# A change to a kernel

A Trainium2 kernel in raw Bass. Each change is traced through the code before it is run; then its result is given, and at the end why.

## The inputs

From the reference program:

~~~python
D_MODEL = 1024
BATCH = 1
SEQ = 256
DEPTH = 2
N_MIXERS = 2
ALPHA = (2 * DEPTH) ** 0.25
BETA = (8 * DEPTH) ** -0.25
CHUNK = 64
LN_EPS = 1e-5
NEG_BIG = -1e30
GLA_HEADS = 4
GLA_DK = D_MODEL // 2
GLA_DV = D_MODEL
GLA_RANK = 16
GLA_TEMP = 16.0
GLA_IN = 2 * GLA_DK + 2 * GLA_DV + GLA_RANK
MLSTM_HEADS = 4
MLSTM_DH = D_MODEL // MLSTM_HEADS
CONV_W = 4
MLSTM_IN = 4 * D_MODEL + 2 * MLSTM_HEADS
N_EXPERTS = 16
N_GROUPS = 4
TOP_K = 2
D_FF = D_MODEL // 2
N_GLA_LAYERS = (DEPTH + 1) // 2
N_MLSTM_LAYERS = DEPTH // 2
HEAD_DIM = 64
A_Q_HEADS = 8
A_KV_HEADS = 2
B_GROUPS = ((128, 1), (512, 4), (2048, 16))
B_HEADS = 4
N_B = len(B_GROUPS)
D_FF_2 = 4 * D_MODEL
GRID_W = 64
ROPE_THETA = 10000.0
Q_BLOCK = 128
EPS = 1e-6
A_Q_W = A_Q_HEADS * HEAD_DIM
A_KV_W = A_KV_HEADS * HEAD_DIM
B_W = B_HEADS * HEAD_DIM
IN_SIZES = [A_Q_W, A_KV_W, A_KV_W] + [B_W] * (3 * N_B) + [D_MODEL, D_MODEL]
IN_W = sum(IN_SIZES)
IN_SPLITS = [int(v) for v in np.cumsum(IN_SIZES)[:-1]]
def setup_inputs(seed=0):
    out = dict(first_inputs(seed))
    for name, value in second_inputs(seed + 1).items():
        if name != "x":
            out[name + "_2"] = value
    return out
def setup_inputs(seed=0):
    import zlib
    import numpy as np
    out = dict(_drawn_inputs(seed))
    spreads = {}
    factors = {'gla_b_gate': 2.864,
     'gla_norm_g': 4.01,
     'mlstm_conv_b': 8.0,
     'mlstm_norm_g': 5.806,
     'g_mix_2': 4.83,
     'q_norm_a_2': 8.0,
     'k_norm_a_2': 8.0,
     'q_norm_b_2': 8.0,
     'k_norm_b_2': 8.0}
    for name, (base, spread) in spreads.items():
        noise = np.random.default_rng([zlib.crc32(name.encode()), seed]).standard_normal(out[name].shape)
        drawn = base * np.exp(spread * noise) if base else spread * noise
        out[name] = __import__('jax').numpy.asarray(drawn.astype(out[name].dtype))
    for name, factor in factors.items():
        out[name] = (out[name] * factor).astype(out[name].dtype)
    return out
~~~

## The kernel

This version passes the check below. Parts that the changes do not touch are left out, as marked.

~~~python
import concourse.bass as bass
from concourse import mybir
from contextlib import ExitStack
import numpy as np
F32 = mybir.dt.float32
F32R = mybir.dt.float32r
I32 = mybir.dt.int32
ALU = mybir.AluOpType
ACT = mybir.ActivationFunctionType
AX = mybir.AxisListType
MUL, ADD, SUB, MAX, MIN, NOP = ALU.mult, ALU.add, ALU.subtract, ALU.max, ALU.min, ALU.bypass
ALPHA = float(4 ** 0.25)
# ... lines 13 to 18 left out
    def wait_ge(self, sem, n):
        if sem is not None and self.met.get(id(sem), 0) < n:
            self.e.wait_ge(sem, n)
            self.met[id(sem)] = n
# ... lines 23 to 33 left out
class Feed:
# ... lines 35 to 38 left out
        self.at, self.u, self.units, self.splits, self.late = 0, 0, [], [], []
    def step(self):
        kind, c, half = self.events[self.at]
# ... lines 42 to 52 left out
    def unit(self, early=True):
        u, out = self.u, []
        self.u += 1
        while self.at < len(self.events):
            if len(self.units) > u:
                if not early or (len(self.splits) >= NC and self.splits[len(self.splits) - NC] >= u):
                    break
                if self.events[self.at][1] in self.stops or len(self.units) > u + NC:
                    break
            out += self.step()
        return u, out
# ... lines 64 to 71 left out
    def some_late(self, n):
        out, self.late = self.late[:n], self.late[n:]
        return out
# ... lines 75 to 86 left out
def walk_b(nb, kt, halved=False, staggered=False):
# ... lines 88 to 112 left out
    place, before, turn, uses = [], [], [], {}
# ... lines 114 to 122 left out
def run_a(name, mt, kt, feed, tick=None):
    for what, n, i in walk_a(mt, kt):
# ... lines 125 to 133 left out
def run_b(name, nb, kt, feed, tick=None, half=None, last=None, halved=False, staggered=False, after=None):
    us = []
    for what, n, x in walk_b(nb, kt, halved, staggered):
        if what == "half" and half:
            yield from half()
        elif what == "unit":
            u, split = feed.unit(n)
            us.append(u)
            yield from split
        elif what == "mm":
            yield (name, n, x, tuple(us))
            us.clear()
# ... lines 146 to 153 left out
class Side:
# ... lines 155 to 163 left out
                self.parts.pop(0)
        return out
    def drain(self):
        out = []
# ... lines 168 to 173 stand in the diff
    feed.late = [(x, n) for x, n in feed.late if x == "lo"]
    yield ("ln_stats",)
    if not turned:
        for t in range(2):
            yield ("ln_x", t, 0)
# ... lines 179 to 190 stand in the diff
    def tick():
        at[0] += 1
        return [("route", at[0] - 4)] if at[0] in (4, 5) else []
    return tick
def walk_gla(feed):
    for g in range(4):
        yield ("xs", g)
# ... lines 198 to 233 left out
def walk_moe(feed, key):
# ... lines 235 to 288 left out
    for p in range(9):
        for s in range(6):
            if (p == 8 and s < 4) or (p == 0 and s > 3):
                continue
            us = []
# ... lines 294 to 377 left out
def walk_rms(feed, sums, first):
    yield from (("sum_row", k) for k in sums[1:])
    yield from (("sum_turn", k) for k in sums)
    yield ("rms",)
# ... lines 382 to 392 stand in the diff
def sums_up(sums):
    yield from (("sum_up", k) for k in sums)
    yield from (("sum_row", k) for k in sums[:1])
def walk_attention(feed, sums):
    turns, pending, pairs = [], [], []
    def rope(n):
# ... lines 399 to 403 left out
        turns.append([LAG, n])
        pending.append(n)
# ... lines 406 to 433 left out
    for job in with_turns("qkv", run_b("qkv", 6, 8, feed, lambda: side.advance(2))):
        yield job
        if job[0] == "qkv_out" and job[2] == 1:
            side.parts.append(rope(job[1]))
    side.parts.append(attention())
# ... lines 439 to 443 left out
    side.parts.append(spread(0))
# ... lines 445 to 449 left out
    yield [("spread_diag", which)]
    yield [("spread", which, 0)]
    yield [("spread", which, 1)]
# ... lines 453 to 462 stand in the diff
            for w in range(2):
                u, split = feed.unit()
                yield from split
                yield ("down", i - 1, w, u)
    us = []
    for _ in range(2):
        u, split = feed.unit(False)
        us.append(u)
        yield from split
    for t in range(2):
        for n in range(2):
            yield ("last", t, n, tuple(us))
# ... lines 475 to 477 left out
def two_block_kernel(nc, D, out, small):
    ctx = ExitStack()
    with ctx:
        def sb(name, shape, dt=F32):
            return ctx.enter_context(nc.sbuf_tensor(name, shape, dt))
        count, at, S = {}, {}, {}
# ... lines 484 to 487 left out
        def to(kind, *name):
            count[kind] = count.get(kind, 0) + 1
            if name:
                at[name] = (signal(kind), count[kind])
            return signal(kind), 1
# ... lines 493 to 497 left out
        def after(*name):
            return at.get(name, (None, 0)) if rehearsing[0] else at[name]
        def also(name, other):
            at[name] = after(*other)
        rehearsing = [True]
        bank = {}
        PS = [ctx.enter_context(nc.psum_tensor(f"ps{i}", [128, 512], F32)) for i in range(8)]
        cst = sb("cst", [128, small["cst"][1]])
        vec = sb("vec", [128, small["vec"][1]])
        C = {n: cst[:, o:o + w] for n, (o, w) in small["cst"][0].items()}
        VE = {n: vec[:, o:o + w] for n, (o, w) in small["vec"][0].items()}
        ident = C["ident"]
# ... lines 510 to 515 left out
        F = sb("F", [128, 8, 256])
# ... lines 517 to 519 left out
        TH = T2[:, 0:2048].rearrange("p (k i) -> p k i", k=8)
        TL = T2[:, 2048:4096].rearrange("p (k i) -> p k i", k=8)
        ACC = sb("ACC", [128, 2048])
        FLAG = sb("FLAG", [1, 2], I32)
        ADA = sb("ADA", [128, 2, 48])
# ... lines 525 to 551 left out
        place, before, turn, uses = places(chunks, [s for i in range(2) for s in small["spare"][i]])
# ... lines 553 to 601 left out
        class moe_mem:
# ... lines 603 to 613 left out
            GS = tiny("m_gs8", 8)
# ... lines 615 to 630 left out
        class block_mem:
# ... lines 632 to 647 left out
            XN = ar(8192, 2, 1024)
# ... lines 649 to 657 left out
        LN_XN = ar(13312, 2, 1024)
        def norm_mem(q):
            return VE["ln_g"][:, 8 * q:8 * q + 8], VE["ln_b"][:, 8 * q:8 * q + 8], (moe_mem.GB if q % 2 else LNG)
        def sum_mem(key):
            layer, blk = key
            return ar(10240 + 512 * (blk % 2), 512) if layer or blk == 2 else moe_mem.GR
        def tensor_program(e):
# ... lines 665 to 667 left out
            def mm(o, l, r, a, z):
                return e.matmul(o, l, r, start=a, stop=z, skip_group_check=True)
            def take(*name):
                b = bank[name] = free.pop(0)
                if b in freed:
                    w.wait_ge(*after(*freed.pop(b)))
                return PS[b]
            def give(b, *name):
                b = bank[b]
                freed[b] = name
                free.append(b)
            def unit(u):
                c, half, n = plan.units[u]
                if n is None:
                    w.wait_ge(*loaded(c, half))
                    return raw[place[c]][:, 1024 * half:1024 * half + 1024], None
                w.wait_ge(*after("lo", n))
                return hi[n % NC], lo[n % NC]
            def block_a(name, job, kt, xs, th, tl, freed_by, x=None):
# ... lines 687 to 694 left out
                for k in range(kt):
                    if k % 2 == 0:
                        w.wait_ge(*after(*xs[k // 2]))
# ... lines 698 to 704 left out
                if m % per == per - 1:
                    ins.then_inc(*to("unit", "used", u))
# ... lines 707 to 712 left out
            def block_b(name, job, kt, xs, th, tl, freed_by, ordered=False):
                n, gs, us = job
# ... lines 715 to 718 left out
                got = []
                for u in us:
                    got.append(unit(u))
                for t in range(2):
# ... lines 723 to 727 left out
                    for g, u, (h, l) in zip(gs, us, got):
                        w.wait_ge(*after(*xs[g]))
                        for j in range(2):
                            k, c = 2 * g + j, slice(512 * j, 512 * j + 512)
                            mm(o, rows(th, k), h[:, c], k == 0, False)
                            mm(o, rows(th, k), l[:, c], False, False)
                            ins = mm(o, rows(tl, k), h[:, c], False, k == kt - 1)
                        if t:
                            ins.then_inc(*to("unit", "used", u))
                    if t == 0 and ends:
                        ins.then_inc(*to("tile", name, n, 0))
                if ends:
                    also((name, n, 1), ("used", us[-1]))
                    for t in range(2):
                        give((name, n, t), *freed_by, n, t)
            def turn_four(p, src, g, *name):
                for t in range(2):
                    for k in range(2):
                        ins = e.transpose(p[:, 256 * k + 128 * t:256 * k + 128 * t + 128],
                                          src[:, t, 128 * (2 * g + k):128 * (2 * g + k) + 128], ident)
                ins.then_inc(*to("tile", *name))
            def ada_sum(key):
                p = take("sum_up", key)
                acc = ACCS[(1 + key[1]) % 3 if key[0] else 0]
                w.wait_ge(*after("ada_sum", key))
                for j in range(4):
                    ins = mm(p[32 * j:32 * j + 32, :], C["ones"][:, 0:32], acc[:, 512 * j:512 * j + 512], True, True)
                ins.then_inc(*to("tile", "sum_up", key))
                give(("sum_up", key), "sum_row", key)
            def sum_turn(key):
                p = take("sum_turn", key)
                w.wait_ge(*after("sum_row", key))
                for j in range(4):
                    ins = e.transpose(p[:, 128 * j:128 * j + 128], sum_mem(key)[:, 128 * j:128 * j + 128], ident)
                ins.then_inc(*to("tile", "sum_turn", key))
                give(("sum_turn", key), "sum_out", key)
            def layer_norm(q, turned):
                for what, *a in walk_ln(feed, turned):
                    if what == "ln_turn":
                        g = a[0]
                        p = take("ln_turn", q, g)
# ... lines 769 to 775 stand in the diff
                    w.wait_ge(*after("cst"))
                    w.wait_ge(*after("route_w", i))
                    mm(p[:, 0:256], C["ones"], moe_mem.RG, True, True).then_inc(*to("tile", "route", i))
                    give(("route", i), "route_sum", i)
            def turn_heads(i, g, YN):
# ... lines 781 to 783 left out
                turn_four(p, YN, g, "heads", i, g)
                give(("heads", i, g), "heads_lo", i, g)
            def gla():
                m = gla_mem
                xs = [("xs", g) for g in range(4)]
                heads = [("heads_lo", 0, g) for g in range(4)]
                for what, *a in walk_gla(feed):
                    if what == "qk":
                        block_a("qk", a, 8, xs, TH, TL, ("qk_out", a[0]))
                    elif what == "v":
                        block_b("v", a, 8, xs, TH, TL, ("v_out",))
                    elif what == "r":
                        block_b("r", a, 8, xs, TH, TL, ("r_out",))
                    elif what == "o":
                        block_b("o0", a, 8, heads, TH, TL, ("o_out", 0))
# ... lines 799 to 863 left out
            def moe(i):
# ... lines 865 to 872 left out
                for what, *a in walk_moe(feed, (0, i)):
# ... lines 874 to 946 left out
                    elif what == "up":
                        x, n, half, us = a
# ... lines 949 to 951 left out
                        got = [unit(u)[0] for u in us]
# ... lines 953 to 973 left out
                    elif what == "down":
                        x, n, us = a
                        p = take("down", i, x, n)
                        got = [unit(u)[0] for u in us]
# ... lines 978 to 1049 left out
            def mlstm():
                m = mlstm_mem
                xs = [("ln_split", 1, g) for g in range(4)]
                heads = [("heads_lo", 1, g) for g in range(4)]
                causal, one = C["tri3"][:, 0:128], C["ones"][:, 0:1]
                for what, *a in walk_mlstm(feed):
# ... lines 1056 to 1065 left out
                    elif what == "g_rows":
                        p = take("g_rows")
                        mg = VE["mgate"].rearrange("p (k e) -> p k e", k=8)
                        w.wait_ge(*after("ln_split", 1, 3))
# ... lines 1070 to 1121 left out
                    elif what == "values":
# ... lines 1123 to 1138 left out
                        for h in (2 * hp, 2 * hp + 1):
                            o, v = p[:, 256 * (h % 2):256 * (h % 2) + 256], slice(256 * h, 256 * h + 256)
# ... lines 1141 to 1152 left out
                        turn_heads(1, a[0], m.YN)
            def modulate(l, blk, sums, first):
                src = block_mem.XN
                for what, *a in walk_rms(feed, sums, first):
                    if what == "sum_turn":
                        sum_turn(a[0])
                    elif what == "rms_turn":
                        g = a[0]
                        p = take("rms_turn", l, blk, g)
# ... lines 1162 to 1168 stand in the diff
                for j in range(4):
                    ins = mm(p[:, 128 * j:128 * j + 128], C["ones"], block_mem.DG[which][:, 4 * n + j, :], True, True)
                ins.then_inc(*to("tile", "spread", l, which, n))
                give(("spread", l, which, n), "spread_out", l, which, n)
            def attention(l, sums):
                m = block_mem
                xs = [("rms_split", l, 0, g) for g in range(4)]
# ... lines 1176 to 1180 left out
                for what, *a in walk_attention(feed, sums):
                    if what == "qkv":
                        block_b(f"qkv{l}", a, 8, xs, TH, TL, ("qkv_out", l), True)
                    elif what == "gate":
                        block_a(f"gate{l}", a, 8, xs, TH, TL, ("gate_out", l, a[0]))
# ... lines 1186 to 1190 left out
                    elif what == "o":
                        block_b(f"o_{l}", a, 8, [("mixed", l, g) for g in range(4)], TH, TL, ("x_mid", l))
# ... lines 1193 to 1234 left out
                    elif what == "value":
# ... lines 1236 to 1260 left out
                        also(("value", l, two[0]), ("value", l, two[1]))
# ... lines 1262 to 1267 left out
            def feed_forward(l, sums):
                m = block_mem
                def down(i, x, t, n, h, lw):
# ... lines 1271 to 1273 left out
                    mm(o, rh, lw[:, HALF[n]], False, False)
                    return mm(o, rl, h[:, HALF[n]], False, k == 31)
                for t in range(2):
                    for n in range(2):
# ... lines 1278 to 1298 stand in the diff
                        h, lw = unit(u)
                        w.wait_ge(*after("square_lo", l, i))
                        for n in range(2):
                            for t in range(2):
                                ins = down(i, x, t, n, h, lw)
                        ins.then_inc(*to("unit", "used", u))
                        also(("ff_down", l, i), ("used", u))
                    elif what == "last":
                        t, n, us = a
                        got = [unit(u) for u in us]
                        w.wait_ge(*after("square_lo", l, 15))
                        for x in range(2):
                            ins = down(15, x, t, n, *got[x])
                        if (t, n) == (1, 1):
                            ins.then_inc(*to("unit", "used", us[0]))
                            also(("used", us[1]), ("used", us[0]))
                            also(("ff_last", l, t, n), ("used", us[0]))
# ... lines 1316 to 1328 left out
            feed.some_late(1)
# ... lines 1330 to 1334 left out
        def scalar_program(e):
            w = Waits(e)
            feed = Feed(chunks, stops)
            def hi_part(n):
# ... lines 1339 to 1341 left out
                if n >= NC:
                    w.wait_ge(*after("used", plan.splits[n - NC]))
# ... lines 1344 to 1346 left out
                            w.wait_ge(*after(*done))
                e.activation(hi[n % NC][:, :], raw[place[c]][:, 1024 * half:1024 * half + 1024],
                             ACT.Copy).then_inc(*to("hi", "hi", n))
# ... lines 1350 to 1364 stand in the diff
                w.wait_ge(*after(kind + "_col", *name, 2 * g + 1))
                e.activation(TH[:, two, :], F[:, two, :], ACT.Copy).then_inc(*to("column", kind + "_hi", *name, g))
            rs, nb = tiny("ln_rs", 2), tiny("ln_nb", 2)
            def layer_norm(q, turned):
                gain, shift, _ = norm_mem(q)
                for what, *a in walk_ln(feed, turned):
                    if what == "hi":
                        hi_part(a[0])
                    elif what == "ln_rows":
                        w.wait_ge(*after("ln_shift", q))
                        for n in range(2):
# ... lines 1376 to 1383 stand in the diff
                w.wait_ge(*after("norm_scale", i))
                for t in range(2):
                    for h in (2 * hp, 2 * hp + 1):
                        x = 4 * t + h
                        p = PS[bank[f"values{i}", t, hp]][:, 256 * (h % 2):256 * (h % 2) + 256]
                        ins = e.activation(YN[:, t, 256 * h:256 * h + 256], p, ACT.Identity, scale=rs[:, x:x + 1],
                                           bias=nb[:, x:x + 1])
                    ins.then_inc(*to("row", "normed", i, hp, t))
            def turn_heads(i, g):
                p = PS[bank["heads", i, g]]
                w.wait_ge(*after("heads", i, g))
                for k in range(2):
                    kt = 2 * g + k
                    ins = e.activation(TH[:, kt, :], p[:, 256 * k:256 * k + 256], ACT.Copy,
                                       scale=halfg[:, 8 * i + kt:8 * i + kt + 1])
                ins.then_inc(*to("column", "heads_hi", i, g))
            def gla():
                m = gla_mem
                for what, *a in walk_gla(feed):
                    if what == "hi":
                        hi_part(a[0])
                    elif what == "xs":
                        two = slice(2 * a[0], 2 * a[0] + 2)
                        w.wait_ge(*after("x_t", a[0] // 2))
                        e.activation(TH[:, two, :], F[:, two, :], ACT.Copy).then_inc(*to("column", "xs_hi", a[0]))
# ... lines 1409 to 1412 left out
                    elif what == "constants":
                        w.wait_ge(*after("vec"))
                        e.activation(tiny("c_th", 8), VE["c"], ACT.Tanh, scale=0.5).then_inc(*to("func", "c_tanh"))
                        w.wait_ge(*after("cst"))
                        e.activation(IDR[:, :], ident, ACT.Copy).then_inc(*to("func", "ident_r"))
# ... lines 1418 to 1421 left out
                    elif what == "soft":
                        w.wait_ge(*last("func"))
                        e.activation(m.LA, m.LA, ACT.Exp, scale=-1.0).then_inc(*to("func"))
                        w.wait_ge(*last("func"))
                        e.activation(m.LA, m.LA, ACT.Ln, bias=1.0).then_inc(*to("func", "log1p"))
# ... lines 1427 to 1438 left out
                    elif what == "q_e":
                        w.wait_ge(*after("q_e"))
                        e.activation(m.E1, m.BT, ACT.Exp, scale=-1.0).then_inc(*to("func", "e_minus"))
                    elif what == "qk_out":
# ... lines 1443 to 1445 left out
                        e.activation(dst, PS[bank["qk", n]][:, :].rearrange("p (h i) -> p h i", h=2), ACT.Copy,
                                     scale=128 ** -0.5 if n < 2 else 1.0).then_inc(*to("tile_out", "qk_out", n))
# ... lines 1448 to 1453 left out
                    elif what == "r_out":
                        n, t = a
                        w.wait_ge(*after("r", n, t))
                        e.activation(m.SR[:, t, HALF[n]], PS[bank["r", n, t]][:, :], ACT.Tanh,
                                     scale=0.5).then_inc(*to("func", "r_tanh", n, t))
# ... lines 1459 to 1462 left out
            def moe(i):
                m = moe_mem
                gain, shift, _ = norm_mem(2 * i)
                for what, *a in walk_moe(feed, (0, i)):
                    if what == "hi":
                        hi_part(a[0])
                    elif what == "ln_turn":
                        g = a[0]
                        w.wait_ge(*after("ln_turn", 2 * i, g))
                        e.activation(F[:, 2 * g:2 * g + 2, :], PS[bank["ln_turn", 2 * i, g]][:, :].rearrange("p (k i) -> p k i", k=2),
                                     ACT.Copy).then_inc(*to("column", "ln_col", 2 * i, g))
                    elif what == "rows":
# ... lines 1475 to 1477 left out
                        e.activation(x, x, ACT.Identity, scale=rs[:, t:t + 1],
                                     bias=nb[:, t:t + 1]).then_inc(*to("row", "ln_row", 2 * i, t, n))
                    elif what == "sum_row":
                        sum_row(a[0])
                    elif what == "x_hi":
                        n = a[0]
                        for t in range(2):
                            w.wait_ge(*after("ln_row", 2 * i, t, n))
                            e.activation(m.XH[:, t, HALF[n]], X[:, t, HALF[n]], ACT.Copy).then_inc(*to("func", "x_hi", i, t, n))
                    elif what == "affinity":
                        w.wait_ge(*after("logits", i))
                        e.activation(m.aff, m.aff, ACT.Tanh, scale=0.5).then_inc(*to("tile_out", "affinity", i))
# ... lines 1490 to 1509 left out
                    elif what == "silu":
# ... lines 1511 to 1514 left out
                        e.activation(m.TT, PS[bank["up", i, x, 0]][:, :], ACT.Tanh, scale=0.5).then_inc(*to("func", "tanh", i, x))
# ... lines 1516 to 1522 left out
                    elif what == "y":
                        x, n = a
                        w.wait_ge(*after("down", i, x, n))
                        w.wait_ge(*after("gain", i, x))
# ... lines 1527 to 1531 left out
                        e.activation(m.YH[:, HALF[n]], PS[bank["down", i, x, n]][:, :], ACT.Copy,
                                     scale=m.GS[:, x:x + 1]).then_inc(*to("tile_out", "y_hi", i, x, n))
# ... lines 1534 to 1540 left out
            def full_scalar(i):
# ... lines 1542 to 1544 left out
                for k in range(8):
                    v.wait_ge(*after("f_turn", i, k))
                    e.activation(F[:, k, :], PS[spare[k % 4]][:, 0:256], ACT.Copy).then_inc(*to(f"full_func{i}", "f_xt", i, k))
# ... lines 1548 to 1555 left out
            def mlstm():
                m = mlstm_mem
                cw, cb = VE["conv_w"].rearrange("p (j m) -> p j m", j=4), VE["conv_b"]
                for what, *a in walk_mlstm(feed):
                    if what == "hi":
                        hi_part(a[0])
                    elif what == "g_rows":
                        w.wait_ge(*after("g_rows"))
                        e.activation(m.RO[1][0:8, :], PS[bank["g_rows",]][0:8, 0:256], ACT.Identity,
                                     bias=VE["mbias"][0:8, :]).then_inc(*to("tile_out", "g_row"))
                    elif what == "log_f" and a[0] == 0:
                        w.wait_ge(*after("f_abs"))
                        e.activation(m.th, m.th, ACT.Tanh, scale=0.5).then_inc(*to("func", "f_tanh"))
                    elif what == "max_cols":
                        w.wait_ge(*after("max_col"))
                        e.activation(em, em, ACT.Exp, scale=-1.0).then_inc(*to("func", "e_m"))
                    elif what == "p_exp":
                        w.wait_ge(*after("p_logit", 1))
                        e.activation(m.PT, m.PT, ACT.Exp, scale=-1.0).then_inc(*to("func", "p_exp"))
# ... lines 1575 to 1579 left out
                    elif what == "qk_out":
                        n = a[0]
                        w.wait_ge(*after("qk1", n))
                        for x in range(2):
                            mt = 2 * n + x
                            ins = e.activation(m.CV[:, mt, :], PS[bank["qk1", n]][:, 256 * x:256 * x + 256], ACT.Identity,
                                               scale=cw[:, 3, mt:mt + 1], bias=cb[:, mt:mt + 1])
# ... lines 1587 to 1590 left out
                        e.activation(m.TQ[:, n % 2, :].rearrange("p (i j) -> p i j", i=2), m.CV[:, 2 * n:2 * n + 2, :],
                                     ACT.Tanh, scale=0.5).then_inc(*to("func", "conv_tanh", n))
                    elif what == "og_out":
# ... lines 1594 to 1596 left out
                        e.activation(m.SO[:, t, HALF[n]], PS[bank["og", n, t]][:, :], ACT.Tanh,
                                     scale=0.5).then_inc(*to("tile_out", "og_out", n, t))
# ... lines 1599 to 1608 left out
            def modulate(l, blk, sums, first):
                m = block_mem
                scg, rs = tiny("b_scg", 8), tiny("b_rs", 2)
                shift = ADA[:, l, 24:32] if blk else ADA[:, l, 0:8]
                for what, *a in walk_rms(feed, sums, first):
# ... lines 1614 to 1617 left out
                    elif what == "rms":
                        w.wait_ge(*after("rms", l, blk))
                        for n in range(2):
                            e.activation(m.XN[:, 1, HALF[n]], X[:, 1, HALF[n]], ACT.Copy,
# ... lines 1622 to 1629 stand in the diff
                for what, *a in walk_attention(feed, sums):
                    if what == "hi":
                        hi_part(a[0])
                    elif what == "qkv_out":
# ... lines 1634 to 1658 left out
                    elif what == "gate_out":
# ... lines 1660 to 1663 left out
                        e.activation(m.GA[:, 2 * n:2 * n + 2, :], PS[bank[f"gate{l}", n]][:, :].rearrange("p (k i) -> p k i", k=2),
                                     ACT.Tanh, scale=0.5).then_inc(*to("tile_out", "gate_out", l, n))
                    elif what == "score":
                        for j in (2 * a[0], 2 * a[0] + 1):
# ... lines 1668 to 1672 left out
                            for k in range(of):
# ... lines 1674 to 1678 left out
                                for q in range(2):
                                    o = m.PB[jj % 8][:, q, :]
                                    src = PS[bank["score", l, j]][:, 256 * q:256 * q + 256] if g is None else o
# ... lines 1682 to 1704 left out
                    elif what == "ba_out":
                        n = a[0]
                        w.wait_ge(*after("mix", l, n))
                        e.activation(TH[:, 2 * n:2 * n + 2, :], m.GA[:, 8 + 2 * n:10 + 2 * n, :], ACT.Copy,
                                     scale=0.5).then_inc(*to("column", "mixed_hi", l, n))
# ... lines 1710 to 1722 left out
            def feed_forward(l, sums):
                m = block_mem
                for what, *a in walk_ff(feed, sums):
                    if what == "hi":
                        hi_part(a[0])
                    elif what == "up_out":
                        i = a[0]
                        w.wait_ge(*after("ff_up", l, i))
                        if i > 1:
                            w.wait_ge(*after("square_lo", l, i - 2))
                        e.activation(m.RR[i % 2], PS[bank["ff_up", l, i]][:, :], ACT.Relu).then_inc(*to("tile_out", "relu", l, i))
# ... lines 1734 to 1760 left out
        def vector_program(e):
# ... lines 1762 to 1764 left out
            def ts(o, a, s1, s2, op0, op1):
                return e.tensor_scalar(o, a, s1, s2, op0=op0, op1=op1)
# ... lines 1767 to 1773 left out
            def ada_step(c):
                _, _, layer, blk, k = chunks[c]
# ... lines 1776 to 1778 left out
                if k == 0:
# ... lines 1780 to 1787 left out
                    ts(acc, r, cc, None, MUL, NOP).then_inc(*to("ada", "ada", c))
# ... lines 1789 to 1793 left out
            def sum_out(key):
                layer, blk = key
                o = layer * 48 + blk * 16
                w.wait_ge(*after("sum_turn", key))
                columns = [x.rearrange("p (c b) -> p c b", c=4) for x in (ADA[:, layer, 16 * blk:16 * blk + 16], VE["b_ada"][:, o:o + 16])]
# ... lines 1799 to 1807 left out
            def rsqrt(o, x, n, two, by=1.0):
                y, p = two[:, 0:n], two[:, n:2 * n]
                w.wait_ge(*last("step"))
                ts(y.bitcast(I32), x.bitcast(I32), -0.5, 1597463007.0, MUL, ADD).then_inc(*to("step"))
                first = last("step")
                ts(o, x, -27.0 / 1024.0 * by, None, MUL, NOP).then_inc(*to("step"))
# ... lines 1814 to 1823 left out
                w.wait_ge(*last("step"))
                tt(p, p, o, MUL).then_inc(*to("step"))
                w.wait_ge(*last("step"))
# ... lines 1827 to 1839 stand in the diff
                tt(TL[:, two, :], F[:, two, :], TH[:, two, :], SUB).then_inc(*to("v_split", kind + "_split", *name, g))
            mv, rs, nb = tiny("ln_mv", 4, 2), tiny("ln_rs", 2), tiny("ln_nb", 2)
            def ln_x(q, t, s):
# ... lines 1843 to 1847 left out
                if q == 1 and s == 0:
                    for n in range(2):
                        w.wait_ge(*after("ln_row", 1, t, n))
                    tt(X[:, t, :], LN_XN[:, t, :], gb[:, 0:1024], MUL).then_inc(*to("row_out"))
# ... lines 1852 to 1863 left out
            def ln_stats():
# ... lines 1865 to 1869 left out
                ts(ve, mv[:, :, 1], 1e-5, None, ADD, NOP).then_inc(*to("step"))
                rsqrt(rs, ve, 2, tiny("ln_nr", 4)).then_inc(*to("step"))
                w.wait_ge(*last("step"))
            def layer_norm(q, turned):
                gain, shift, gb = norm_mem(q)
                for what, *a in walk_ln(feed, turned):
# ... lines 1876 to 1880 left out
                    elif what == "ln_rows":
                        for n in range(2):
                            ts(LN_XN[:, 0, HALF[n]], PS[bank["y", 0, 0, n]][:, :], mv[:, 0, 0:1], rs[:, 0:1], SUB,
# ... lines 1884 to 1891 stand in the diff
                m, (gain, shift, _) = moe_mem, norm_mem(2 * i)
                rg = m.RG.rearrange("p (w k e) -> p w k e", w=2, k=8)
                if x == 0:
                    rt = VE["router"].rearrange("p (k e) -> p k e", k=8)
                    w.wait_ge(*after("vec"))
                    for n, v in enumerate((gain, shift)):
# ... lines 1898 to 1914 left out
            def norm_scale(i, rd):
# ... lines 1916 to 1919 left out
                if rd is None:
                    w.wait_ge(*last("step"))
                    ts(ve, hmv[:, :, 1], 1e-5, None, ADD, NOP).then_inc(*to("step"))
                else:
# ... lines 1924 to 1927 left out
                    ts(ve, ve, 1e-5, None, ADD, NOP).then_inc(*to("step"))
# ... lines 1929 to 1934 left out
            def turn_heads(i, g):
                w.wait_ge(*after("heads_hi", i, g))
                for k in range(2):
                    kt = 2 * g + k
# ... lines 1939 to 1951 left out
            def gla():
# ... lines 1953 to 1958 left out
                for what, *a in walk_gla(feed):
                    common(what, a)
                    if what == "xs":
                        two = slice(2 * a[0], 2 * a[0] + 2)
                        w.wait_ge(*after("xs_hi", a[0]))
                        tt(TL[:, two, :], F[:, two, :], TH[:, two, :], SUB).then_inc(*to("v_split", "xs", a[0]))
                    elif what == "constants":
# ... lines 1966 to 1969 left out
                        ts(c_act, u, 0.5, None, MUL, NOP).then_inc(*to("step", "c_act"))
                        ts(halfg, vec[:, g0:g0 + 16], 0.5, None, MUL, NOP).then_inc(*to("step", "halfg"))
# ... lines 1972 to 2023 left out
            def moe(i):
                m = moe_mem
                gain, shift, _ = norm_mem(2 * i)
# ... lines 2027 to 2029 left out
                def ranks(x, n, o, more):
                    xs = x.rearrange("p (g e) -> p g e", e=n)
# ... lines 2032 to 2170 left out
            def mlstm():
# ... lines 2172 to 2179 left out
                for what, *a in walk_mlstm(feed):
# ... lines 2181 to 2198 left out
                    elif what == "log_f":
# ... lines 2200 to 2207 left out
                        ts(m.q, m.q, -2.0, None, MUL, NOP).then_inc(*to("step"))
# ... lines 2209 to 2294 left out
            def modulate(l, blk, sums, first):
                m = block_mem
                ss, rms, scg = tiny("b_ss", 2), tiny("b_rs", 2), tiny("b_scg", 8)
                scale, shift = (ADA[:, l, 32:40], ADA[:, l, 24:32]) if blk else (ADA[:, l, 8:16], ADA[:, l, 0:8])
                gain = VE["g_mlp" if blk else "g_mix"][:, 8 * l:8 * l + 8]
                for what, *a in walk_rms(feed, sums, first):
                    common(what, a)
                    if what == "rms":
                        for t in range(2):
                            for n in range(2):
                                w.wait_ge(*after("x_square", 2 * l if blk else 2 * l - 1, t, n))
                        stt(ss, SSP[:, :, 0], 1024.0 * 1e-6, SSP[:, :, 1], ADD, ADD).then_inc(*to("step"))
                        rsqrt(rms, ss, 2, tiny("b_nr", 4), 32.0).then_inc(*to("step", "rms", l, blk))
                        w.wait_ge(*last("step"))
                        for n in range(2):
                            ts(m.XN[:, 0, HALF[n]], X[:, 0, HALF[n]], rms[:, 0:1], None, MUL,
                               NOP).then_inc(*to("v_row", "rms_row", l, blk, 0, n))
                    elif what == "rms_gain":
                        w.wait_ge(*after("sum_out", (l, blk)))
# ... lines 2314 to 2321 stand in the diff
                sec = (2, 5)[which]
                w.wait_ge(*after("sum_out", (l, 1 + which)))
                for j in range(8):
                    ins = ts(block_mem.DG[which][:, j, :], ident, ADA[:, l, 8 * sec + j:8 * sec + j + 1], None, MUL, NOP)
# ... lines 2326 to 2333 left out
            def attention(l, sums):
# ... lines 2335 to 2339 left out
                def largest(j):
# ... lines 2341 to 2362 left out
                    ts(mx[:, 0:2], mx[:, 0:2], -m.SC, None, MUL, NOP).then_inc(*to("step", "max", l, i))
# ... lines 2364 to 2382 left out
                for what, *a in walk_attention(feed, sums):
# ... lines 2384 to 2390 left out
                    if what == "rope_sum":
# ... lines 2392 to 2396 left out
                        ts(sv, sv, 1.0 / 64.0, 1e-6, MUL, ADD).then_inc(*to("step"))
# ... lines 2398 to 2560 left out
        def sync_program(e):
# ... lines 2562 to 2583 left out
            def full_loads(i):
                v = Waits(e)
                v.wait_ge(*after("scatter", i, 7, 1))
                for x in range(16):
                    up = (6 * x - 4 if x > 1 else 0) if x % 2 == 0 else (6 * x - 9 if x > 1 else 1)
# ... lines 2589 to 2702 left out
        up = [np.concatenate([_move(i["moe_w1"][n, e]), _move(i["moe_w3"][n, e])]) for e in range(16)]
        down = [_move(i["moe_w2"][n, e]) for e in range(16)]
        up, down = ([_two(x[e], x[e + 1]) for e in range(0, 16, 2)] for x in (up, down))
# ... lines 2706 to 2798 left out
    ins = {k: np.asarray(v) for k, v in inputs.items()}
# ... lines 2800 to 2804 left out
~~~

## The check

Each version is built for the chip and then run in the instruction-level simulator with its race detector on. The run must end, and the outputs must be finite and agree with the reference within bounds. A version can fail by a data race, a semaphore race, a deadlock, NaN or inf, wrong values, a read of memory that it has not written, or a refusal by the build. The simulator fills memory that was never written with NaN and refuses most reads of bytes that still belong to an earlier tile.

## Change 1, to the kernel above

~~~diff
--- before.py
+++ after.py
@@ -168,6 +168,15 @@
         while self.parts:
             out += self.advance()
         return out
+def turned_columns(kind, feed, late):
+    for g in range(4):
+        yield (kind + "_turn", g)
+        if g:
+            yield (kind + "_split", g - 1)
+        yield (kind + "_hi", g)
+        if g == 2:
+            yield from feed.some_late(late)
+    yield (kind + "_split", 3)
 def walk_ln(feed, turned):
     feed.late = feed.ahead(NC)
     yield from ((x, n) for x, n in feed.late if x == "hi")
@@ -179,12 +188,8 @@
             yield ("ln_x", t, 1)
         return
     yield ("ln_rows",)
-    yield from feed.some_late(2)
-    for g in range(4):
-        yield ("ln_turn", g)
-        if g % 2:
-            yield ("ln_split", g - 1)
-            yield ("ln_split", g)
+    yield from feed.some_late(1)
+    yield from turned_columns("ln", feed, 1)
     yield from feed.some_late(NC)
 def routing():
     at = [0]
@@ -382,11 +387,7 @@
     yield from (("sum_out", k) for k in sums)
     yield ("rms_gain",)
     yield from feed.some_late(1)
-    for g in range(4):
-        yield ("rms_turn", g)
-        if g % 2:
-            yield ("rms_split", g - 1)
-            yield ("rms_split", g)
+    yield from turned_columns("rms", feed, 0)
     yield from feed.some_late(NC)
     if not first:
         yield from feed.ahead(3)
@@ -453,10 +454,15 @@
 def walk_ff(feed, sums):
     side = Side(spread(1))
     for i in range(16):
+        us = []
         for w in range(2):
             u, split = feed.unit()
+            us.append(u)
             yield from split
-            yield ("up", i, w, u)
+            if i:
+                yield ("up", i, (w,), (u,))
+        if i == 0:
+            yield ("up", 0, (0, 1), tuple(us))
         yield ("up_out", i)
         if i:
             yield from side.advance()
@@ -769,7 +775,7 @@
                         w.wait_ge(*after("ln_row", q, 0, g // 2))
                         w.wait_ge(*after("ln_row", q, 1, g // 2))
                         turn_four(p, LN_XN, g, "ln_turn", q, g)
-                        give(("ln_turn", q, g), "ln_col", q, 2 * g + 1)
+                        give(("ln_turn", q, g), "ln_hi", q, g)
             def route(i, x):
                 if x:
                     p = take("route", i)
@@ -1162,7 +1168,7 @@
                         w.wait_ge(*after("rms_row", l, blk, 0, g // 2))
                         w.wait_ge(*after("rms_row", l, blk, 1, g // 2))
                         turn_four(p, src, g, "rms_turn", l, blk, g)
-                        give(("rms_turn", l, blk, g), "rms_col", l, blk, 2 * g + 1)
+                        give(("rms_turn", l, blk, g), "rms_hi", l, blk, g)
             def spread_rows(l, which, n):
                 p = take("spread", l, which, n)
                 w.wait_ge(*after("diag", l, which, n))
@@ -1278,21 +1284,26 @@
                         take("ff_y", l, t, n)
                 for what, *a in walk_ff(feed, sums):
                     if what == "up":
-                        i, x, u = a
-                        if x == 0:
+                        i, xs, us = a
+                        if xs[0] == 0:
                             take("ff_up", l, i)
                         p = PS[bank["ff_up", l, i]]
-                        h, lw = unit(u)
-                        for k in range(8):
-                            if k % 2 == 0:
-                                w.wait_ge(*after("rms_split", l, 2, k // 2))
-                            o, c = p[:, 256 * x:256 * x + 256], slice(128 * k, 128 * k + 128)
-                            mm(o, h[:, c], TH[:, k, :], k == 0, False)
-                            mm(o, h[:, c], TL[:, k, :], False, False)
-                            ins = mm(o, lw[:, c], TH[:, k, :], False, k == 7)
-                        ins.then_inc(*to("unit", "used", u))
-                        also(("ff_up", l, i), ("used", u))
-                        if x:
+                        got = []
+                        for u in us:
+                            got.append(unit(u))
+                        for g in range(4):
+                            w.wait_ge(*after("rms_split", l, 2, g))
+                            for x, u, (h, lw) in zip(xs, us, got):
+                                o = p[:, 256 * x:256 * x + 256]
+                                for k in (2 * g, 2 * g + 1):
+                                    c = slice(128 * k, 128 * k + 128)
+                                    mm(o, h[:, c], TH[:, k, :], k == 0, False)
+                                    mm(o, h[:, c], TL[:, k, :], False, False)
+                                    ins = mm(o, lw[:, c], TH[:, k, :], False, k == 7)
+                                if g == 3:
+                                    ins.then_inc(*to("unit", "used", u))
+                        also(("ff_up", l, i), ("used", us[-1]))
+                        if xs[-1]:
                             give(("ff_up", l, i), "relu", l, i)
                     elif what == "down":
                         i, x, u = a
@@ -1350,15 +1361,10 @@
             def sum_row(key):
                 w.wait_ge(*after("sum_up", key))
                 e.activation(sum_mem(key), PS[bank["sum_up", key]][:, :], ACT.Copy).then_inc(*to("tile_out", "sum_row", key))
-            def columns(kind, name, l, g, scale, bias, both):
+            def column(kind, name, g, scale, bias):
                 w.wait_ge(*after(kind + "_turn", *name, g))
-                p = PS[bank[(kind + "_turn", *name, g)]]
-                for k in range(2):
-                    kt = 2 * g + k
-                    if both and g % 2:
-                        continue
-                    e.activation(F[:, kt, :], p[:, 256 * k:256 * k + 256], ACT.Identity, scale=scale[:, kt:kt + 1],
-                                 bias=bias[:, kt:kt + 1]).then_inc(*to("column", kind + "_col", *name, kt))
+                e.activation(F[:, 2 * g, :], PS[bank[(kind + "_turn", *name, g)]][:, 0:256], ACT.Identity, scale=scale[:, 2 * g:2 * g + 1],
+                             bias=bias[:, 2 * g:2 * g + 1]).then_inc(*to("column", kind + "_col", *name, 2 * g))
             def column_hi(kind, name, g):
                 two = slice(2 * g, 2 * g + 2)
                 w.wait_ge(*after(kind + "_col", *name, 2 * g))
@@ -1376,8 +1382,8 @@
                             e.activation(LN_XN[:, 1, HALF[n]], PS[bank["y", 0, 1, n]][:, :], ACT.Identity, scale=rs[:, 1:2],
                                          bias=nb[:, 1:2]).then_inc(*to("row", "ln_row", q, 1, n))
                     elif what == "ln_turn":
-                        columns("ln", (q,), q, a[0], gain, shift, True)
-                    elif what == "ln_split":
+                        column("ln", (q,), a[0], gain, shift)
+                    elif what == "ln_hi":
                         column_hi("ln", (q,), a[0])
             def head_norm(i, hp, YN):
                 rs, nb = tiny("hn_rs", 8), tiny("hn_nb", 8)
@@ -1622,8 +1628,8 @@
                                          scale=rs[:, 1:2]).then_inc(*to("row", "rms_row", l, blk, 1, n))
                     elif what == "rms_turn":
                         w.wait_ge(*after("rms_gain", l, blk))
-                        columns("rms", (l, blk), l, a[0], scg, shift, True)
-                    elif what == "rms_split":
+                        column("rms", (l, blk), a[0], scg, shift)
+                    elif what == "rms_hi":
                         column_hi("rms", (l, blk), a[0])
             def attention(l, sums):
                 m = block_mem
@@ -1827,13 +1833,11 @@
                 return stt(o, p, 9.0 / 16.0 * by, y, ADD, MUL)
             def stats(t, n, z):
                 e.bn_stats(LNS[:, 12 * t + 6 * n:12 * t + 6 * n + 6], z).then_inc(*to("stats"))
-            def columns(kind, name, g, scale, shift):
+            def column(kind, name, g, scale, shift):
                 w.wait_ge(*after(kind + "_turn", *name, g))
-                p = PS[bank[(kind + "_turn", *name, g)]]
-                for k in range(2):
-                    kt = 2 * g + k
-                    ts(F[:, kt, :], p[:, 256 * k:256 * k + 256], scale[:, kt:kt + 1], shift[:, kt:kt + 1], MUL,
-                       ADD).then_inc(*to("v_column", kind + "_col", *name, kt))
+                kt = 2 * g + 1
+                ts(F[:, kt, :], PS[bank[(kind + "_turn", *name, g)]][:, 256:512], scale[:, kt:kt + 1], shift[:, kt:kt + 1], MUL,
+                   ADD).then_inc(*to("v_column", kind + "_col", *name, kt))
             def column_lo(kind, name, g):
                 two = slice(2 * g, 2 * g + 2)
                 w.wait_ge(*after(kind + "_hi", *name, g))
@@ -1884,8 +1888,8 @@
                                MUL).then_inc(*to("v_row", "ln_row", q, 0, n))
                     elif what == "ln_x":
                         ln_x(q, *a)
-                    elif what == "ln_turn" and a[0] % 2:
-                        columns("ln", (q,), a[0], gain, shift)
+                    elif what == "ln_turn":
+                        column("ln", (q,), a[0], gain, shift)
                     elif what == "ln_split":
                         column_lo("ln", (q,), a[0])
             def route(i, x):
@@ -2314,8 +2318,8 @@
                         w.wait_ge(*after("sum_out", (l, blk // 2)))
                         stt(scg, scale, 1.0, gain, ADD, MUL).then_inc(*to("step", "rms_gain", l, blk))
                         w.wait_ge(*last("step"))
-                    elif what == "rms_turn" and a[0] % 2:
-                        columns("rms", (l, blk), a[0], scg, shift)
+                    elif what == "rms_turn":
+                        column("rms", (l, blk), a[0], scg, shift)
                     elif what == "rms_split":
                         column_lo("rms", (l, blk), a[0])
             def spread_diag(l, which):
~~~

### Trace

1. The diff, hunk by hunk.
 - `turned_columns` is new: per g it yields turn, the split of g-1 and hi, then a last split 3.
 - `walk_ln`: `some_late(2)` becomes 1, plus 1 after g == 2. The generator replaces the paired splits.
 - `walk_rms`: the same generator with late 0.
 - `walk_ff`: at i = 0 both units are fetched first, then one job `("up", 0, (0, 1), us)`. Later i keep one job per unit.
 - Tensor `layer_norm` and `modulate`: the turn bank is now freed by `ln_hi`/`rms_hi`, not by column 2g+1.
 - Tensor `feed_forward`: the loops become g, then x, then k over one bank `ff_up`, halves 0:256 and 256:512.
 - Scalar `columns` becomes `column`: bank half 0:256 into `F[:, 2g]`, semaphore `column`. `column_hi` moves to the hi job.
 - Vector `columns` becomes `column`: bank half 256:512 into `F[:, 2g+1]`, semaphore `v_column`. It now runs for every g.

2. Job order of `turned_columns`: turn0, hi0, turn1, split0, hi1, turn2, split1, hi2, late, turn3, split2, hi3, split3. Scalar does column 0, then hi0, which waits on `_col` 0 (its own) and on `_col` 1. Vector writes column 1 at turn0, before its first wait on a hi. Middle trip g = 2: scalar writes column 4 and vector column 5; vector's split1 waits for hi1, already reachable. Last trip: columns 6 and 7, hi3, split3. Is there a cycle? Each hi needs a vector column issued earlier than any split that needs that hi, so none forms here.

3. Names and counts. Scalar columns increment `column` and vector columns `v_column`, each a single producer, as before. `also` and `after` resolve by name. `column_hi` records `kind + "_hi", *name, g`, which matches the new `give(..., "ln_hi", q, g)` and `"rms_hi", l, blk, g`. The hi follows waits on both columns, so the next PE write to that bank comes after both reads. The bank release closes.

4. Does the new ownership of F make a write-after-read fault? Scalar now writes kt 2 and 6, vector kt 1 and 5. Earlier TL splits read F, the PE waited for those splits, and the new columns wait for a later turn by the PE. Vector's own split waited for the scalar hi read. The visible chain orders both. TH and TL are consumed by earlier PE matmuls, and matmuls complete in program order, so the turn's increment covers them.

5. Can the two column reads meet in one bank? For g = 0, scalar reads `[:, 0:256]` and vector reads `[:, 256:512]` of `PS[bank[turn 0]]`. Both wait only on `_turn` g = 0 and nothing orders one after the other. Before, even g was read by scalar alone and odd g by vector alone, so each bank had one reader. The Trainium skill's "PSUM — Partial Sum Buffer" says ScalarE and VectorE accesses to one bank and quadrant in the same cycle collide, reads against reads and disjoint columns included. This is a real hazard on the chip. It depends on overlap in time, and both are reads, so no memory value is contested in the sense of a read and a write. Whether the detector reports a pair of reads is not settled by the printed lines. It stays open.

6. Late items. The `some_late` changes move "lo" items among jobs in one shared walk. `some_late(0)` gives nothing, and the trailing `some_late(NC)` empties the list as before. It closes.

7. `walk_ff` at i = 0. Unit 0 is fetched, then unit 1. During the second call, a look-ahead split may reuse a slot of unit 0, since the test is `splits[...] >= u` with u one higher. That hi waits for `used` of unit 0, which the PE gives only in the joint job. Does the PE need something behind it? It needs unit 1's lo; the steps that produce unit 1 precede the look-ahead ones in the feed, and all rms splits precede the feed-forward walk. The PE can go on, so this wait is met. For i = 1 to 15 the tuples are `(0,), (u,)` and `(1,), (u,)`. `take` happens at xs[0] == 0 and `give` at xs[-1] == 1, once each.

8. Increments in the joint job: at g = 3, x = 0 gives `used` us[0] and x = 1 gives `used` us[1]. `also(("ff_up", l, 0), ("used", us[-1]))` names the second, issued last, and matmuls complete in order. The relu therefore waits for all the matmuls.

9. The accumulation itself. The job has `o = p[:, 256 * x:256 * x + 256]`, both halves of one 2 KiB bank (512 fp32), with `mm(o, h[:, c], TH[:, k, :], k == 0, False)` as the start. The output spans 128 partitions, all four quadrants. By hand at i = 0:
 - g = 0, x = 0, k = 0: start True. Bits are cleared over the bank, and columns 0:256 are written and their bits set. The two further products and all three of k = 1 add.
 - g = 0, x = 1, k = 0: start True again. Does it clear only columns 256:512? The same PSUM page says `first_mm` clears the bits of the whole bank on each quadrant written, whichever bytes are written. The bits of 0:256 are now clear, the data kept.
 - g = 1, x = 0, k = 2: the first matmul has start False, the bit is clear, so it overwrites. The sum over k = 0 and 1 is lost. The following products add.
 - g = 1, x = 1, k = 2: the bits of 256:512 are still set, so it adds correctly.
 - g = 3: x = 0 ends with k = 2..7 only, x = 1 with k = 0..7.

10. Did the old order share this? Before, x = 0 finished all eight k before x = 1 issued its start, and nothing accumulated on 0:256 afterwards. Clearing the bits leaves the data readable, so that was sound. For i ≥ 1 the new code still runs one x per job. Only i = 0 is interleaved, in each layer.

11. Does it reach the output? `("relu", l, 0)` reads all 512 columns of the bank. Half 0 holds 128 hidden features for 256 tokens, each missing 256 of 1024 input terms. These are squared and go through the down product into every output column. The result is finite and visibly off against a computation that keeps hi and lo parts for near-fp32 accuracy. `skip_group_check=True` means no group check is asked for on these matmuls.

12. Weighing. The lost partial sum happens on every schedule, since the PE's order is fixed and the simulator follows the written-bits. The collision of step 5 comes earlier in the program, but needs simultaneous reads and a detector that counts two reads. Slots, names, semaphores and bank release hold. The forecast is wrong values from the interleaved `ff_up` groups, with the shared-bank column reads as the main alternative.

Verdict before the run: it gives wrong values (chance of passing: 5 in 100).

### Result

The version failed with a data race.

~~~text
PsumBankConflict: PSUM bank conflict (core 0): Activation READ(ps3) and the earlier DVE READ(ps3) both use PSUM bank 3, partitions 0-31, and nothing orders them: the earlier instruction is DVE instruction #239 and engine Activation is only synchronized with DVE instructions through #236.
Prior Instruction I-3741 : DVE TensorScalarPtr wait:S[s_tile]>=90 out=[dt.float32@F_set+256:[[2048, 128], [1, 256]]] in=[dt.float32@ps3_set+256:[[512, 128], [1, 256]], dt.float32@vec_set+233:[[617, 128], [1, 1]], dt.float32@vec_set+265:[[617, 128], [1, 1]]] op0=AluOpType.mult reverse0=False op1=AluOpType.add reverse1=False apply_transpose=False is_tensor_scalar_addr=False is_scalar_tensor_tensor=False is_tensor_tensor_scan=False negate_second_output=False  update:S[s_v_column]++1
Current Instruction I-1399 : ACT Activation wait:S[s_tile]>=90 out=[dt.float32@F_set:[[2048, 128], [1, 256]]] in=[dt.float32@ps3_set:[[512, 128], [1, 256]], dt.float32@vec_set+264:[[617, 128], [1, 1]], dt.float32@vec_set+232:[[617, 128], [1, 1]], 0] func=ActivationFunctionType.Identity  update:S[s_column]++1
~~~

## Trying a fix

Step 5 found this pair: DVE #239 reads `ps3` columns 256:512 into `F_set+256`, the Activation reads columns 0:256 into `F_set`. Both wait only for `s_tile` >= 90, and Activation knows DVE through #236. Step 9's interleaved starts are a second fault and are mended too.

~~~diff
--- before.py
+++ after.py
@@ -1298,5 +1298,5 @@
                                 for k in (2 * g, 2 * g + 1):
                                     c = slice(128 * k, 128 * k + 128)
-                                    mm(o, h[:, c], TH[:, k, :], k == 0, False)
+                                    mm(o, h[:, c], TH[:, k, :], k == 0 and x == xs[0], False)
                                     mm(o, h[:, c], TL[:, k, :], False, False)
                                     ins = mm(o, lw[:, c], TH[:, k, :], False, k == 7)
@@ -1835,4 +1835,5 @@
                 e.bn_stats(LNS[:, 12 * t + 6 * n:12 * t + 6 * n + 6], z).then_inc(*to("stats"))
             def column(kind, name, g, scale, shift):
+                w.wait_ge(*after(kind + "_col", *name, 2 * g))
                 w.wait_ge(*after(kind + "_turn", *name, g))
                 kt = 2 * g + 1
~~~

The vector read now follows the scalar read of its bank in both norms. Scalar column g needs only earlier vector columns, so no cycle forms. In the joint job only x = 0 starts; x = 1 finds cleared bits and overwrites, and no partial sum is lost. Later jobs start as before. No count or buffer changes. Left-out uses of `F` or the look-ahead feed could still hide another race, which is the main remaining risk. Chance of passing: 82 in 100.

The patched version passed the check.

The pass confirms that `w.wait_ge(*after(kind + "_col", *name, 2 * g))` removes the reported conflict and brings no deadlock in the checked run; the patched version was not run on a chip. The wait cures the fault and keeps one column per engine in every turn, giving up the overlap of a bank's two reads. The `k == 0 and x == xs[0]` line was never tested alone, so its effect is not proven.

## Why change 1 failed

The deciding rule is in the message and in the Trainium skill's "PSUM — Partial Sum Buffer": two engines on one bank and quadrant collide, reads against reads and disjoint columns included. Before the change, `if both and g % 2: continue` and `elif what == "ln_turn" and a[0] % 2` gave each turned bank one reading engine. By that page a chip is harmed when the reads overlap in time: error 1004 and mostly wrong data. That overlap is not run here.

The trace in hindsight. Step 5 found the exact pair, then left it open with "Whether the detector reports a pair of reads is not settled by the printed lines". The check runs a race detector, and the message shows that it counts two unordered reads of one bank. Missing order was already established in that step, so overlap in time did not have to be shown.

Its remark that no value is contested between a read and a write does not excuse the pair, since the page reports wrong data for colliding readers.

Step 12 then ranked this below the `ff_up` sum, although it noted that the column reads come earlier. Its claim that the collision "needs simultaneous reads" is true of a chip but false of the check, which asks only whether the two reads are ordered, so the forecast of wrong values was wrong.

Steps 9 to 11 describe a second fault that follows from the PSUM page. No run shows its effect: the first one stopped before it, and the patched version mends both places at once. Whether it alone would have passed the bounds on the outputs therefore stays open.

To carry over. When a change lets two different engines access one PSUM bank in the same 32-partition quadrant, look for a wait, direct or through a chain of other waits, that orders the two accesses. Disjoint columns and read-only access do not excuse its absence.
